# A change to a kernel

A Trainium2 kernel in Tile. Each change is traced through the code before it is run; then its result is given, and at the end why.

## The inputs

From the reference program:

~~~python
D_MODEL = 1024
BATCH = 1
SEQ = 256
DEPTH = 1
EPS = 1e-6
GRID_W = 64
D_MIX = D_MODEL
GLA_HEADS = 4
GLA_DK = 64
GLA_DV = 128
GLA_KEY_WIDTH = GLA_HEADS * GLA_DK
GLA_WIDTH = GLA_HEADS * GLA_DV
GLA_GATE_RANK = 16
GLA_GATE_NORM = 16.0
GLA_CHUNK = 64
ATT_HEADS = 8
ATT_KV_HEADS = 2
ATT_HEAD_DIM = 64
ATT_WIDTH = ATT_HEADS * ATT_HEAD_DIM
ATT_KV_WIDTH = ATT_KV_HEADS * ATT_HEAD_DIM
Q_BLOCK = 128
ROPE_THETA = 10000.0
N_GROUPS = 8
EXPERTS_PER_GROUP = 8
N_EXPERTS = N_GROUPS * EXPERTS_PER_GROUP
TOP_K = 2
D_EXPERT = 512
MOE_BLOCK = 128
IN_SIZES = (GLA_KEY_WIDTH, GLA_KEY_WIDTH, GLA_WIDTH, GLA_WIDTH,
            GLA_GATE_RANK, GLA_GATE_RANK,
            ATT_WIDTH, ATT_KV_WIDTH, ATT_KV_WIDTH)
D_IN = 2336
N_MEM = 256
NORM_EPS = 1e-6
NEG_INF = -1e30
MIX_WIDTH = D_MODEL
MOBA_WIDTH = MIX_WIDTH // 2
RET_WIDTH = MIX_WIDTH - MOBA_WIDTH
MOBA_HEAD_DIM = 64
MOBA_HEADS = MOBA_WIDTH // MOBA_HEAD_DIM
MOBA_BLOCK = 256
MOBA_TOPK = 3
MOBA_Q_BLOCK = 32
def setup_inputs(seed=0):
    out = dict(first_inputs(seed))
    for name, value in second_inputs(seed + 1).items():
        if name != "x":
            out[name + "_2"] = value
    return out
def setup_inputs(seed=0):
    import zlib
    import numpy as np
    out = dict(_drawn_inputs(seed))
    spreads = {}
    factors = {'gla_up_fwd_bias': 2.936,
     'gla_out_gain': 3.78,
     'q_norm_gain': 2.859,
     'k_norm_gain': 2.768,
     'b_group': 4.863,
     'b_expert': 5.897,
     'att_out_gain': 4.025,
     'norm2_gain': 2.816}
    for name, (base, spread) in spreads.items():
        noise = np.random.default_rng([zlib.crc32(name.encode()), seed]).standard_normal(out[name].shape)
        drawn = base * np.exp(spread * noise) if base else spread * noise
        out[name] = __import__('jax').numpy.asarray(drawn.astype(out[name].dtype))
    for name, factor in factors.items():
        out[name] = (out[name] * factor).astype(out[name].dtype)
    return out
~~~

## The kernel

This version passes the check below. Parts that the changes do not touch are left out, as marked.

~~~python
import numpy as np
from contextlib import ExitStack
import concourse.bass as bass
import concourse.tile as tile
from concourse import mybir
F32 = mybir.dt.float32
F32R = mybir.dt.float32r
I32 = mybir.dt.int32
U32 = mybir.dt.uint32
AF = mybir.ActivationFunctionType
ALU = mybir.AluOpType
AX = mybir.AxisListType
# ... lines 13 to 18 left out
    same = (s // 64) == (t // 64)
# ... lines 20 to 34 left out
    ss = np.stack([-sin, sin], -1).reshape(256, 64)
# ... lines 36 to 69 left out
class Stream:
    def __init__(self, tc, specs, look):
        self.tc, self.nc, self.look = tc, tc.nc, look
        self.parts = None
        self.tiles, self.units, self.raws, self.out = [], [], {}, {}
        for ap, K, N, ku, plain in specs:
            for k0 in range(0, K, K if plain else ku):
                self.units.append((len(self.tiles), k0, K if plain else ku, N, plain))
            self.tiles.append((ap, K, N, ku))
        self.limit, self.stop = len(self.units), len(self.tiles)
        self.nload = self.nsplit = self.pos = 0
        self.live, self.taken = {}, None
        self.regions, self.pool, self.most = [], None, 0
        self.pieces = lambda i: 1
    def unit_of(self, tile):
        return next((i for i, u in enumerate(self.units) if u[0] == tile), len(self.units))
    def region(self, pool, blocks, until):
        t = pool.tile([128, blocks, 2048], F32, name=f"raw{len(self.regions)}")
        self.regions.append([t, [True] * blocks, until])
# ... lines 89 to 91 left out
    def place(self, t):
# ... lines 93 to 95 left out
        for r in self.regions:
            found, i = [], 0
            while t < r[2] and len(found) < runs and i + n <= len(r[1]):
                if all(r[1][i:i + n]):
                    found.append(i)
# ... lines 101 to 151 left out
    def split(self, upto, pinned=False):
        nc = self.nc
        while self.nsplit < min(upto, self.limit):
# ... lines 155 to 159 left out
            else:
                hi, lo = self.parts(self.nsplit, kn, N)
                a = nc.scalar.activation(hi, w, AF.Copy)
                b = nc.vector.tensor_tensor(out=lo, in0=w, in1=hi.bitcast(F32), op=ALU.subtract)
# ... lines 164 to 166 left out
                self.out[self.nsplit] = (hi, lo)
# ... lines 168 to 182 left out
class Kern:
# ... lines 184 to 196 left out
    def sumsq(self, pool, x, j, tag):
        ss = pool.tile([128, 1], F32, tag=tag + "ss", name=tag + "ss")
        self.nc.scalar.activation(j, x, AF.Square, accum_out=ss)
        return ss
    def square(self, ss, x, j, n, scale=1.0 / 32):
        self.nc.scalar.activation(j[:, 512 * n:512 * n + 512], x, AF.Square, scale=scale, accum_out=ss[:, n:n + 1])
# ... lines 203 to 209 left out
    def bank(self, tag="p", name="pt"):
        return self.psum.tile([128, 512], F32, tag=tag, name=name, bufs=4 if tag == "p" else 1)
    def banks(self, a, name):
        return [self.bank(f"{a}{i}", f"{name}{i}") for i in range(2)]
    def split_ps(self, hi, lo, ps):
        self.nc.scalar.activation(hi, ps, AF.Copy)
        self.nc.vector.tensor_tensor(out=lo, in0=ps, in1=hi.bitcast(F32), op=ALU.subtract)
# ... lines 217 to 223 left out
    def to_feature(self, x, dst_hi, dst_lo, tt, kmajor=False, groups=(0, 1)):
        ts = slice(tt * 128, tt * 128 + 128)
        for g in groups:
            ks = slice(4 * g, 4 * g + 4)
            self.split_ps(dst_hi[:, ks, ts], dst_lo[:, ks, ts], self.turned(x, g, kmajor))
# ... lines 229 to 233 left out
    def mm3(self, ah, al, k, hi, lo, tt, po, N, first, last):
        nc = self.nc
        kn = hi.shape[1]
        for q in range(kn):
            a_h = ah[:, k + q, tt * 128:tt * 128 + 128]
            a_l = al[:, k + q, tt * 128:tt * 128 + 128]
            for n0 in range(0, N, 512):
                o = po[n0 // 512] if isinstance(po, (list, tuple)) else po
                w = min(512, N - n0)
                h, l = hi[:, q, n0:n0 + w], lo[:, q, n0:n0 + w]
# ... lines 244 to 246 left out
    def dense(self, ah, al, kof, outs, N, first, last):
        hi, lo = self.st.next()
        for tt, po in enumerate(outs):
            self.mm3(ah, al, kof, hi, lo, tt, po, N, first, last)
# ... lines 251 to 256 left out
    def phase_a(self):
# ... lines 258 to 268 left out
        x, xn = self.h, self.xn
# ... lines 270 to 288 left out
        for i, n in enumerate(("q_norm_gain", "k_norm_gain")):
# ... lines 290 to 303 left out
        for g in range(2):
            gs = slice(4 * g, 4 * g + 4)
            for tt in range(2):
                ts = slice(tt * 128, tt * 128 + 128)
                t = T.tile([128, 4, 128], F32, tag="s2", bufs=3, name="t")
# ... lines 309 to 312 left out
        for tt in range(2):
            j = A.tile([128, 1024], F32, tag="la", name="junk")
            ss = self.sumsq(T, x[:, tt, :], j, "x")
            r.append(self.rstd(T, ss, 1, 1.0 / 1024, "x"))
            t = T.tile([128, 1], F32, tag="r8", name="r8")
            nc.vector.tensor_scalar(t, r[tt], 0.125, None, op0=ALU.mult)
            r8.append(t)
        zat = self.zat = A.tile([128, 2, 672], F32, tag="zat", name="zat")
        av = self.av = A.tile([128, 2, 128], F32, name="av")
        self.mixed = [xn[:, tt, :] for tt in range(2)]
        def proj(N, *dst):
            ps = self.banks("y", "pp")
            self.dense_in(N, (uh, ul), ps)
            for tt in range(2):
                for d, o, f, s in dst:
                    w = d.shape[-1]
                    nc.scalar.activation(d[:, tt, :], ps[tt][:, o:o + w], f, scale=s[tt])
        proj(512, (zat[:, :, 0:512], 0, AF.Copy, r))
        proj(288, (zat[:, :, 512:672], 0, AF.Copy, r), (av, 160, AF.Copy, r))
# ... lines 332 to 335 left out
        proj(512, (qk[:, :, 0:256], 0, AF.Copy, r8), (qk[:, :, 256:512], 256, AF.Copy, r))
        self.gqa(qT, kT, ag, 0)
        gv = A.tile([128, 2, 512], F32, tag="gv", name="gv")
        proj(512, (gv, 0, AF.Copy, r))
# ... lines 340 to 342 left out
        for tt in range(2):
# ... lines 344 to 349 left out
        for tt in range(2):
            self.to_feature(self.mixed[tt], mh, ml, tt, kmajor=True, groups=(1,))
        self.gla(la, qk, gv, gg, og)
        self.py = [self.banks(t, "py") for t in ("y", "g")]
# ... lines 354 to 357 left out
        for tt in range(2):
# ... lines 359 to 373 left out
    def gqa_prep(self):
# ... lines 375 to 377 left out
        for tt in range(2):
            x = zat[:, tt, 32:672]
            x3 = x.rearrange("p (h d) -> p h d", d=64)
            sq = T.tile([128, 640], F32, tag="x10", name="sq", bufs=1)
            ss = T.tile([128, 10], F32, tag="ss10", name="ss10")
            nc.scalar.activation(sq, x, AF.Square)
            nc.vector.tensor_reduce(ss, sq.rearrange("p (h d) -> p h d", d=64), AX.X, ALU.add)
            r = self.rstd(T, ss, 10, 1.0 / 64, "qk")
            xn = T.tile([128, 10, 64], F32, tag="x10", name="xn10", bufs=1)
            nc.vector.tensor_tensor(out=xn, in0=x3, in1=r[:, :, None].to_broadcast([128, 10, 64]), op=ALU.mult)
            t1 = A.tile([128, 10, 64], F32, tag="gg", name="t10")
            t2 = A.tile([128, 10, 64], F32, tag="gv", name="u10")
            for i, hs in ((0, slice(0, 8)), (1, slice(8, 10))):
                nh = hs.stop - hs.start
                nc.vector.tensor_tensor(out=t1[:, hs, :], in0=xn[:, hs, :],
                                        in1=self.cg[:, tt, i:i + 1, :].to_broadcast([128, nh, 64]), op=ALU.mult)
                for a in range(2):
                    nc.vector.tensor_tensor(out=t2[:, hs, a::2], in0=xn[:, hs, 1 - a::2],
                                            in1=self.sg[:, tt, i:i + 1, a::2].to_broadcast([128, nh, 32]), op=ALU.mult)
            nc.vector.tensor_tensor(out=t1[:, 0:8, :], in0=t1[:, 0:8, :], in1=t2[:, 0:8, :], op=ALU.add)
            kd = T.tile([128, 2, 2, 64], F32, tag="x10", name="kd", bufs=1)
# ... lines 399 to 405 left out
            nc.scalar.activation(qT[:, :, ts], ps.rearrange("p (j t) -> p j t", j=4), AF.Copy)
# ... lines 407 to 411 left out
    def gqa(self, qT, kT, ag, tt):
# ... lines 413 to 416 left out
        for pair in ((0, 2), (1, 3), (4, 6), (5, 7)):
            ps = self.bank()
            b = 64 * (pair[0] % 2)
            for i, h in enumerate(pair):
# ... lines 421 to 424 left out
            P = T.tile([128, 2, 256], F32, tag="s2", bufs=3, name="P")
            for i, h in enumerate(pair):
                nc.scalar.activation(P[:, i, :], ps[:, i * 256:i * 256 + 256], AF.Exp, bias=m[:, i:i + 1],
                                     accum_out=sums[:, h:h + 1])
# ... lines 429 to 433 left out
            PT = T.tile([128, 512], F32, tag="s2", bufs=3, name="PT")
            nc.vector.tensor_copy(PT, pt)
            for i, h in enumerate(pair):
# ... lines 437 to 442 left out
        o = T.tile([128, 8, 64], F32, tag="s2", bufs=3, name="oatt")
        nc.vector.tensor_tensor(out=o, in0=po, in1=rs[:, :, None].to_broadcast([128, 8, 64]), op=ALU.mult)
        o = o.rearrange("p h d -> p (h d)")
        sq = T.tile([128, 640], F32, tag="x10", name="sqo", bufs=1)[:, 0:512]
        ss = self.sumsq(T, o, sq, "o")
        r = self.rstd(T, ss, 1, 1.0 / 512, "o")
        nc.vector.scalar_tensor_tensor(self.mixed[tt][:, 512:1024], o, r, ag, op0=ALU.mult, op1=ALU.mult)
    def decay(self, up, zT):
        nc, c, A, T = self.nc, self.c, self.A, self.TA
        la = A.tile([128, 2, 512], F32, tag="la", name="la")
        for tt in range(2):
# ... lines 454 to 458 left out
        for tt in range(2):
            nc.tensor.matmul(ps[tt], zT[:, tt * 128:tt * 128 + 128], up, start=True, stop=True)
            nc.scalar.activation(e[:, tt, :], ps[tt], AF.Abs)
        nc.scalar.activation(e, e, AF.Exp, scale=-1.0)
        nc.scalar.activation(e, e, AF.Ln, bias=1.0)
        for tt in range(2):
            nc.vector.scalar_tensor_tensor(la[:, tt, :], ps[tt], 0.0, e[:, tt, :], op0=ALU.min, op1=ALU.subtract)
        self.dump("la", la)
        return la
    def gla(self, la, qk, gv, gg, og):
# ... lines 469 to 473 left out
        S = A.tile([128, 2, 2, 256], F32, tag="qT", name="S")
# ... lines 475 to 477 left out
        for tt in range(2):
# ... lines 479 to 481 left out
            nc.scalar.activation(k3[:, tt, :], o3[:, 0:256], AF.Exp, scale=1.0 / 16)
# ... lines 483 to 491 left out
        for tt in range(2):
# ... lines 493 to 495 left out
            for j in range(2):
# ... lines 497 to 503 left out
                nc.scalar.activation(E[:, j, 0:256], pd[:, 0:256], AF.Exp, scale=1.0 / 16)
                nc.scalar.activation(E[:, j, 256:384], pd[:, 384:512], AF.Exp, scale=1.0 / 16)
                nc.scalar.activation(E[:, j, 384:512], pd[:, 0:128], AF.Exp, scale=-1.0 / 16)
                nc.scalar.activation(E[:, j, 512:640], pd[:, 384:512], AF.Exp, scale=-1.0 / 16)
                nc.scalar.activation(E[:, j, 640:768], pd[:, 256:384], AF.Exp, scale=1.0 / 16)
                nc.scalar.activation(q3[:, tt, j, :], o3, AF.Exp, scale=1.0 / 16)
            ps = self.bank()
            for i in range(4):
                nc.tensor.transpose(ps[:, i * 128:i * 128 + 128], qk[:, tt, i * 128:i * 128 + 128], c("ident"))
            for j in range(2):
                for o, col in ((0, j), (384, 2 + j)):
                    ev = E[:, j, o:o + 384].rearrange("p (n t) -> p n t", n=3)
                    nc.vector.tensor_tensor(out=ev, in0=ev,
                                            in1=ps[:, None, col * 128:col * 128 + 128].to_broadcast([128, 3, 128]),
                                            op=ALU.mult)
                nc.vector.tensor_tensor(out=q3[:, tt, j, :], in0=q3[:, tt, j, :], in1=ps[:, j * 128:j * 128 + 128],
                                        op=ALU.mult)
            W = T.tile([128, 512], F32, tag="s2", bufs=3, name="W")
            for par in range(2):
                b = slice(64 * par, 64 * par + 64)
                p1, p2 = self.bank(), self.bank()
                for j in range(2):
                    for d, (ko, qo) in enumerate(((384, 0), (512, 256))):
                        nc.tensor.matmul(p1[:, (2 * d + j) * 128:(2 * d + j) * 128 + 128], E[b, j, ko:ko + 128],
                                         E[b, j, qo:qo + 128], start=True, stop=True, skip_group_check=True)
                    nc.tensor.matmul(p2[:, j * 128:j * 128 + 128], E[b, j, 640:768], E[b, j, 128:256],
                                     start=True, stop=True, skip_group_check=True)
                avw = AB[:, 0, :].rearrange("p (j a t) -> p j a t", j=2, a=2)[:, :, par, :]
                bv = AB[:, 1, :].rearrange("p (j a t) -> p j a t", j=2, a=2)[:, :, par, :]
                p1v = p1.rearrange("p (d j t) -> p d j t", d=2, j=2)
                p2v = p2[:, 0:256].rearrange("p (j t) -> p j t", j=2)
                nc.vector.copy_predicated(avw, mf, p1v[:, 0])
                nc.vector.copy_predicated(bv, mb, p1v[:, 1])
                nc.scalar.activation(avw[0:64, :, 64:128], p2v[0:64, :, 64:128], AF.Copy)
                nc.scalar.activation(avw[64:128, :, 0:64], p2v[64:128, :, 0:64], AF.Copy)
                nc.vector.tensor_tensor(out=W.rearrange("p (j a t) -> p j a t", j=2, a=2)[:, :, par, :], in0=avw, in1=bv,
                                        op=ALU.add)
            po = self.bank()
            for j in range(2):
                nc.tensor.matmul(po[:, 256 * j:256 * j + 256], q3[:, tt, j, :], S[:, tt, j, :],
                                 start=(j == 0), stop=False, skip_group_check=True)
            for h in range(4):
                hs = slice(128 * h, 128 * h + 128)
                nc.tensor.matmul(po[:, hs], W[:, hs], gv[:, tt, hs], start=False, stop=(h == 3), skip_group_check=True)
            o = self.mixed[tt][:, 0:512]
            o4 = o.rearrange("p (h e) -> p h e", h=4)
            sq = T.tile([128, 640], F32, tag="x10", name="sqg", bufs=1)[:, 0:512]
            nc.scalar.activation(sq, po, AF.Square)
            ss = T.tile([128, 4], F32, tag="ss4", name="ss4")
            nc.vector.tensor_tensor(out=o, in0=gg[:, tt, :], in1=po, op=ALU.mult)
            nc.vector.tensor_reduce(ss, sq.rearrange("p (h e) -> p h e", h=4), AX.X, ALU.add)
            r = self.rstd(T, ss, 4, 1.0 / 128, "g4")
            nc.vector.tensor_tensor(out=o4, in0=o4, in1=r[:, :, None].to_broadcast([128, 4, 128]), op=ALU.mult)
    def by_tile(self, acts, outs):
        n = len(acts)
        units = [self.st.next(n - 1 - i) for i in range(n)]
        for tt, po in enumerate(outs):
            for b in range(2):
                self.by_bank(acts, units, tt, b, po[b])
    def by_bank(self, acts, units, tt, b, po):
        nc, n = self.nc, len(acts)
        ts, bs = slice(tt * 128, tt * 128 + 128), slice(512 * b, 512 * b + 512)
        for i, ((ah, al, k), (hi, lo)) in enumerate(zip(acts, units)):
            a_h, a_l, h, l = ah[:, k, ts], al[:, k, ts], hi[:, 0, bs], lo[:, 0, bs]
            nc.tensor.matmul(po, a_h, h, start=False, stop=False)
            nc.tensor.matmul(po, a_h, l, start=False, stop=False)
            nc.tensor.matmul(po, a_l, h, start=False, stop=(i == n - 1))
    def phase_r(self):
        nc, io, c, st, Ap = self.nc, self.io, self.c, self.st, self.Ap
        h, xn, g2 = self.h, self.xn, self.g2
        M = self.M = self.pool("M", 2, "right")
        E1 = self.E1 = self.pool("E1", 1, "right")
        mh, ml, py = self.mh, self.ml, self.py
        wr = M.tile([128, 8, 72], F32, name="wr", bufs=1)
        rb = M.tile([128, 72], F32, name="rb", bufs=1)
        self.row(rb[:, 0:8], io["b_group"][0], nc.gpsimd)
        self.row(rb[:, 8:72], io["b_expert"][0], nc.gpsimd)
        nc.gpsimd.dma_start(wr[:, :, 0:8], io["w_group"][0].rearrange("(k p) g -> p k g", k=8))
        nc.gpsimd.dma_start(wr[:, :, 8:72], io["w_expert"][0].rearrange("(k p) g -> p k g", k=8))
        ss = [M.tile([128, 2], F32, name=f"ss{tt}", bufs=1) for tt in range(2)]
        acts = [(mh, ml, i) for i in range(4)]
# ... lines 585 to 591 stand in the diff
        mg, me, fg, fe = (kt(n, 8) for n in ("mg", "me", "fg", "fe"))
        ig, ie = (kt(n, 8, dt=U32) for n in ("ig", "ie"))
        o1, o2, sel, key, g64 = self.o1, self.o2, self.sel, self.key, self.g64 = [
            kt(n, 64) for n in ("o1", "o2", "sel", "key", "g64")]
        eg = kt("eg", 8)
        gs, d = kt("gs"), kt("d")
        p1, p2 = self.p1, self.p2 = kt("p1"), kt("p2")
        gl = lg[:, :, 0:8]
        slots = c("slots")
        pl, pc = self.banks("y", "pl"), self.bank()
        tt_, stt, ts_ = nc.vector.tensor_tensor, nc.vector.scalar_tensor_tensor, nc.vector.tensor_scalar
        rr = []
        def halves(n):
            return slice(512 * n, 512 * n + 512)
# ... lines 606 to 612 stand in the diff
            for k in range(4 * n, 4 * n + 4):
                nc.tensor.matmul(pl[tt][:, 0:72], xT[:, k, tt * 128:tt * 128 + 128], wr[:, k, :],
                                 start=(k == 0), stop=(k == 7), skip_group_check=True)
# ... lines 616 to 632 stand in the diff
        def best(x, m, i, f):
            nc.vector.max(out=m, in_=x)
            nc.vector.max_index(out=i, in_max=m, in_values=x)
            nc.vector.tensor_copy(f, i)
        def grouped(tt):
            best(gl[:, tt], mg[:, tt], ig[:, tt], fg[:, tt])
        def chosen(tt):
            ts_(pen[:, tt], slots[:, 0:8], fg[:, tt, 0:1], -1e30, op0=ALU.not_equal, op1=ALU.mult)
            tt_(out=v[:, tt].rearrange("p (g e) -> p g e", g=8), in0=lg[:, tt, 8:72].rearrange("p (g e) -> p g e", g=8),
                in1=pen[:, tt, :, None].to_broadcast([128, 8, 8]), op=ALU.add)
            best(v[:, tt], me[:, tt], ie[:, tt], fe[:, tt])
            ts_(o1[:, tt], slots[:, 0:64], fe[:, tt, 0:1], None, op0=ALU.is_equal)
            stt(sel[:, tt], slots[:, 0:64], fe[:, tt, 1:2], o1[:, tt], op0=ALU.is_equal, op1=ALU.add)
        bf = c("before")
        S0 = M.tile([128, 2, 256], F32R, tag="S", name="S0", bufs=1)
        self.S0 = S0.bitcast(F32)
        pg = self.pg = [b.rearrange("p (k s) -> p k s", k=2) for b in self.banks("g", "pg") + [self.bank(), self.bank()]]
        def ranked(tt):
            o = pc[:, 64 * tt:64 * tt + 64]
            nc.tensor.matmul(o, bf[:, 0:128], sel[:, tt], start=True, stop=(tt == 0), skip_group_check=True)
            if tt:
                nc.tensor.matmul(o, bf[:, 128:256], sel[:, 0], start=False, stop=True, skip_group_check=True)
        def placed(tt):
            stt(key[:, tt], pc[:, 64 * tt:64 * tt + 64], 1.0, sel[:, tt], op0=ALU.add, op1=ALU.mult)
            self.onehot(0, S0, (tt,))
        with self.tc.manual_schedule():
            for tt in range(2):
                self.to_feature(self.mixed[tt], mh, ml, tt, kmajor=True, groups=(0,))
            units += [st.next(3 - i) for i in range(4)]
            st.limit = self.marks[1]
            st.region(E1, 2, self.until(FALLBACK_AT + 1))
            st.fill()
            self.by_bank(acts, units, 0, 0, py[0][0])
            self.by_bank(acts, units, 0, 1, py[0][1])
            added(0, 0)
            added(0, 1)
            self.by_bank(acts, units, 1, 0, py[1][0])
            turned(0, 0)
            added(1, 0)
# ... lines 672 to 679 stand in the diff
            self.e2 = st.regions[-1][0]
            st.fill()
            logits(0, 0)
            turned(1, 0)
# ... lines 684 to 692 stand in the diff
            ranked(0)
            scaled(1)
# ... lines 695 to 706 stand in the diff
                                 skip_group_check=True)
            nc.vector.tensor_reduce(d[:, 0:1], pc[:, 128:192], AX.X, ALU.max)
            nc.vector.tensor_copy(self.maxcount, d[:, 0:1])
        def gates():
            tt_(out=eg, in0=gl, in1=mg[:, :, 0:1].to_broadcast([128, 2, 8]), op=ALU.subtract)
            tt_(out=d, in0=me[:, :, 1], in1=me[:, :, 0], op=ALU.subtract)
            nc.scalar.activation(eg, eg, AF.Exp)
            nc.scalar.activation(d, d, AF.Exp)
            nc.vector.tensor_reduce(gs, eg, AX.X, ALU.add)
            stt(p1, d, 1.0, gs, op0=ALU.add, op1=ALU.mult)
            nc.vector.reciprocal(p1, p1)
            tt_(out=p2, in0=d, in1=p1, op=ALU.mult)
            tt_(out=o2, in0=sel, in1=o1, op=ALU.subtract)
            tt_(out=g64, in0=o1, in1=p1[:, :, None].to_broadcast([128, 2, 64]), op=ALU.mult)
            tt_(out=v, in0=o2, in1=p2[:, :, None].to_broadcast([128, 2, 64]), op=ALU.mult)
            tt_(out=g64, in0=g64, in1=v, op=ALU.add)
        self.keys = keys
        self.gates = gates
    def until(self, e):
        return self.first_tile + self.tile_of[e]
    def onehot(self, g, S, tts=(0, 1)):
        for tt in tts:
            self.nc.vector.tensor_tensor(out=S[:, tt].rearrange("p (e s) -> p e s", e=8),
                                         in0=self.c("slots")[:, None, 1:33].to_broadcast([128, 8, 32]),
                                         in1=self.key[:, tt, 8 * g:8 * g + 8, None].to_broadcast([128, 8, 32]),
                                         op=ALU.is_equal)
    def gathered(self, S, pg, tt, ks=range(8)):
        for k in ks:
            b = pg[k // 2 % len(pg)]
            self.nc.tensor.matmul(b[:, k % 2, :], self.xn[:, tt, k::8], S[:, tt], start=(tt == 0 and k % 2 == 0),
                                  stop=(tt == 1), skip_group_check=True)
    def evacuated(self, xs, pg, k0):
        for i, p in enumerate(pg):
            o = xs[:, k0 + 2 * i:k0 + 2 * i + 2]
            if i % 2:
                self.nc.vector.tensor_copy(o, p)
            else:
                self.nc.scalar.activation(o, p, AF.Copy)
    def up_gate(self, xs, w, bank="p"):
        r, (a, b) = w
        lo, d = min(a, b), abs(a - b)
        ps = self.bank(bank)
        for k in range(8):
            for j in range(4):
                self.nc.tensor.matmul(ps[32 * j:32 * j + 32, 0:256], xs[:, k, :],
                                      self.pair(r, lo, d, 512 * k + 128 * j, 128), start=(k == 0), stop=(k == 7),
                                      skip_group_check=True)
        g, u = ps[:, 0:128], ps[:, 128:256]
        return (g, u) if a < b else (u, g)
    def pair(self, r, lo, d, o, n):
        i = o // 2048
        return r[:, lo + i:lo + i + d + 1:d, o % 2048:o % 2048 + n]
    def gated(self, g, u):
        nc, M = self.nc, self.M
        sg = M.tile([128, 128], F32, tag="sg", name="sg")
        hp = M.tile([128, 4, 32], F32, tag="hp", name="hp")
        hT = M.tile([128, 4, 32], F32, tag="hT", name="hT")
        nc.scalar.activation(sg, g, AF.Silu)
        nc.vector.tensor_tensor(out=hp.rearrange("p m q -> p q m"), in0=u.rearrange("p (q m) -> p q m", m=4),
                                in1=sg.rearrange("p (q m) -> p q m", m=4), op=ALU.mult)
        nc.vector.transpose(hT.rearrange("p m s -> p (m s)"), hp.rearrange("p m q -> p (m q)"))
        return hT
    def down(self, hT, r, ys, e, bank="p"):
        nc = self.nc
        py = self.bank(bank)
        for m in range(4):
            for q in range(4):
                nc.tensor.matmul(py[32 * q:32 * q + 32, 0:256], hT[:, m, :], r[:, m, 256 * q:256 * q + 256],
                                 start=(m == 0), stop=(m == 3), skip_group_check=True)
        o = slice(32 * (e % 4), 32 * (e % 4) + 32)
        for q in range(4):
            nc.vector.tensor_copy(ys[o, 256 * q:256 * q + 256], py[32 * q:32 * q + 32, 0:256])
    def turned_back(self, Sg, b):
        nc = self.nc
        ST = self.M.tile([128, 256], F32, tag="ST", name="ST")
        pt = self.bank()
        for tt in range(2):
            nc.tensor.transpose(pt[:, tt * 128:tt * 128 + 128], Sg[:, tt, 128 * b:128 * b + 128], self.c("ident"))
        nc.vector.tensor_copy(ST, pt[:, 0:256])
        return ST
    def scatter(self, ys, ST):
        nc, h = self.nc, self.h
        for tt in range(2):
            pa = self.banks("y", "pa")
            for n in range(2):
                ns = slice(512 * n, 512 * n + 512)
                nc.tensor.matmul(pa[n], ST[:, tt * 128:tt * 128 + 128], ys[:, ns], start=True, stop=True)
                o = h[:, tt, ns]
                nc.vector.tensor_tensor(out=o, in0=pa[n], in1=o, op=ALU.add)
    def experts(self):
        nc, M, st = self.nc, self.M, self.st
        def new(tag, *shape, bufs=2):
            return M.tile([128] + list(shape), F32, tag=tag, name=tag, bufs=bufs)
        xs = new("xs", 8, 256)
        self.evacuated(xs, self.pg, 0)
        S, Sg, nxt, ys, wait = self.S0, None, None, None, []
        for e in range(64):
            g, i = divmod(e, 8)
            if i == 0 and e:
                xs, nxt = nxt, None
            if i % 4 == 0:
                ys = new("ys", 1024)
            gu = self.up_gate(xs[:, :, 32 * i:32 * i + 32], st.next(), "y0" if e == 63 else "p")
# ... lines 810 to 817 left out
            if i == 1:
                Sg = new("Sg", 2, 256, bufs=1)
                nc.vector.tensor_tensor(out=Sg.rearrange("p t (e s) -> p t e s", e=8),
# ... lines 821 to 823 left out
            if i in (2, 6):
                ST = self.turned_back(Sg, i // 4)
            if g < 7:
                if i == 3:
                    S = new("S", 2, 256, bufs=1)
                    self.onehot(g + 1, S)
                if i in (5, 6):
                    if i == 5:
                        nxt = new("xs", 8, 256)
                    ks = range(4 * (i - 5), 4 * (i - 5) + 4)
                    pg = [b.rearrange("p (k s) -> p k s", k=2) for b in self.banks("g", "pg")]
                    for tt in range(2):
                        self.gathered(S, pg, tt, ks)
                    self.evacuated(nxt, pg, ks[0])
# ... lines 838 to 848 left out
            if e == 63:
                return self.last_expert(hT, ys, ST)
            self.down(hT, st.next(), ys, e)
            st.release()
            if i % 4 == 3:
                wait.append((ys, ST))
# ... lines 855 to 864 left out
    def last_gains(self):
        nc, io = self.nc, self.io
        self.row(self.xn[:, 0, :], io["final_gain"], nc.gpsimd)
        g = self.M.tile([8, 2, 128], F32, tag="S", name="g", bufs=1)
# ... lines 869 to 877 left out
    def others(self, banks):
        for b in banks:
# ... lines 880 to 885 left out
            self.pT.append(p)
    def last_expert(self, hT, ys, ST):
        nc, M, st, h = self.nc, self.M, self.st, self.h
        pT = self.pT
        self.down(hT, st.next(), ys, 63, "y1")
# ... lines 891 to 895 left out
        for k in range(8):
            nc.tensor.matmul(pT[k // 2][:, k % 2, :], ys[:, k * 128:k * 128 + 128], ST, start=False, stop=True,
                             skip_group_check=True)
        for b in range(4):
            ks = (2 * b, 2 * b + 1)
            for k in ks:
                nc.scalar.activation(hh[:, k, :], pT[b][:, k % 2, :], AF.Copy, scale=self.gcol[:, k:k + 1])
            for k in ks:
                nc.vector.scalar_tensor_tensor(hl[:, k, :], pT[b][:, k % 2, :], self.gcol[:, k:k + 1],
                                               hh[:, k, :].bitcast(F32), op0=ALU.mult, op1=ALU.subtract)
            if b != 2:
                st.split(C0 + 2 + min(b, 2))
        def back(tt):
            for n in range(2):
                ns = slice(512 * n, 512 * n + 512)
                pa = self.bank()
                nc.tensor.matmul(pa, ST[:, tt * 128:tt * 128 + 128], ys[:, ns], start=True, stop=True)
# ... lines 913 to 922 left out
        H, j = self.H, self.xn[:, 1, :]
        ss, r = [], []
        for t in "xn":
            for tt in range(2):
                ss.append(self.sumsq(H, h[:, tt, :], j, f"{t}{tt}"))
                r.append(self.rstd(H, ss[-1], 1, 1.0 / 1024, f"{t}{tt}"))
            if t == "x":
                for tt in range(2):
                    nc.vector.scalar_tensor_tensor(h[:, tt, :], h[:, tt, :], r[tt], self.xn[:, 0, :], op0=ALU.mult,
                                                   op1=ALU.mult)
                    st.split(C0 + 7 + tt)
        self.rr, self.rr8 = [], []
        for tt in range(2):
            a, b = (H.tile([128, 1], F32, name=f"{n}{tt}") for n in ("rr", "rr8"))
            nc.vector.tensor_tensor(out=a, in0=r[tt], in1=r[2 + tt], op=ALU.mult)
            nc.vector.tensor_scalar(b, a, 0.125, None, op0=ALU.mult)
            self.rr.append(a)
            self.rr8.append(b)
# ... lines 941 to 944 left out
        for tt in range(2):
            self.nc.scalar.activation(self.mqk[:, tt, 512:1024], self.second[tt], AF.Copy, scale=self.rr[tt])
    def parts_c(self):
# ... lines 948 to 950 left out
        def parts(i, kn, N):
            return tuple(PC.tile([128, kn, N], F32R, tag=t, name=f"{t}{i}") for t in ("hi", "lo"))
        self.st.parts = parts
    def open_c(self):
# ... lines 955 to 957 left out
        self.close(self.M, self.RG)
# ... lines 959 to 961 left out
        for tt in range(2):
            self.nc.scalar.activation(self.mqk[:, tt, 0:512], self.first[tt], AF.Copy, scale=self.rr8[tt])
        st.pool, st.most, st.stop = R, RAW - 4, len(st.tiles)
        st.fill()
    def pool(self, name, bufs, side="left"):
        return self.tc.alloc_tile_pool(name=name, bufs=bufs, side=side, reuse_waits="tile")
# ... lines 968 to 970 left out
    def setup(self, ctx):
        tc, nc, io = self.tc, self.nc, self.io
        self.psum = ctx.enter_context(tc.tile_pool(name="ps", bufs=4, space=PSUM))
        K = self.K = ctx.enter_context(tc.tile_pool(name="K", bufs=1))
        self.h = K.tile([128, 2, 1024], F32, name="h")
        self.xn = K.tile([128, 2, 1024], F32, name="xn")
# ... lines 977 to 983 left out
        for i, f in enumerate((specs_a, specs_m, specs_c)):
            for ap, K, N, ku in f(io):
                n = K // 2 if K * N > 2048 and i != 1 else K
                for k in range(0, K, n):
                    specs.append((ap if n == K else ap[:, k:k + n], n, N, min(n, ku), i == 1))
            marks.append(len(specs))
# ... lines 990 to 999 left out
    def fallback(self):
        tc, nc, c, io, h, xn = self.tc, self.nc, self.c, self.io, self.h, self.xn
# ... lines 1002 to 1007 left out
        def new(tag, *shape, bufs=1):
            return F.tile([128] + list(shape), F32, tag=tag, name=tag, bufs=bufs)
        def load(w, e, kn):
            t = new("fw", 2, kn, bufs=2)
            return t, lambda k0: nc.sync.dma_start(
                t, w[bass.ds(e, 1), :, k0:k0 + 2, :].rearrange("o p k f -> (o p) k f"))
        with tc.If(most > cap):
            base, at, x = new("base", 1), new("at", 2, 2), new("x", 64)
            for tt in range(2):
                for i, o in enumerate((self.o1, self.o2)):
                    nc.vector.scalar_tensor_tensor(x, c("slots")[:, 0:64], 256.0, self.key[:, tt], op0=ALU.mult,
                                                   op1=ALU.add)
# ... lines 1020 to 1022 left out
            with tc.For_i(0, 64, 1) as e:
                with tc.For_i(0, 2, 1):
                    S, Sg, place = new("S", 2, n), new("Sg", 2, n), new("place", n)
                    nc.vector.tensor_scalar(place, c("slots")[:, 1:n + 1], base, None, op0=ALU.add)
                    for tt in range(2):
# ... lines 1028 to 1030 left out
                        nc.vector.tensor_scalar(Sg[:, tt], S[:, tt], self.p1[:, tt:tt + 1], None, op0=ALU.mult)
                        nc.vector.scalar_tensor_tensor(Sg[:, tt], t, self.p2[:, tt:tt + 1], Sg[:, tt], op0=ALU.mult,
                                                       op1=ALU.add)
                        nc.vector.tensor_tensor(out=S[:, tt], in0=S[:, tt], in1=t, op=ALU.add)
                    xs = new("xs", 8, n)
                    for k in range(8):
                        ps = self.bank()
                        for tt in range(2):
                            nc.tensor.matmul(ps[:, 0:n], xn[:, tt, k::8], S[:, tt], start=(tt == 0), stop=(tt == 1))
                        nc.vector.tensor_copy(xs[:, k], ps[:, 0:n])
                    sb = []
                    for w in (G, U):
                        ps = self.bank()
                        for q in range(4):
                            t, go = load(w, e, 512)
                            go(2 * q)
                            for k in range(2):
                                nc.tensor.matmul(ps[0:n, :], xs[:, 2 * q + k, :], t[:, k, :],
                                                 start=(q == 0 and k == 0), stop=(q == 3 and k == 1))
                        s = new("fu" if sb else "fg", 512)
                        nc.scalar.activation(s[0:n], ps[0:n], AF.Copy if sb else AF.Silu)
                        sb.append(s)
# ... lines 1053 to 1066 left out
                    ys = new("ys", 1024)
                    for b in range(2):
                        nc.vector.tensor_copy(ys[0:n, 512 * b:512 * b + 512], py[b][0:n])
                    for tt in range(2):
                        ps = self.bank()
                        nc.tensor.transpose(ps[0:n, 0:128], Sg[:, tt], c("ident"))
                        ST = new("ST", 128)
                        nc.vector.tensor_copy(ST[0:n], ps[0:n, 0:128])
                        for b in range(2):
                            pa = self.bank()
                            nc.tensor.matmul(pa, ST[0:n], ys[0:n, 512 * b:512 * b + 512], start=True, stop=True)
# ... lines 1078 to 1097 left out
        for tt in range(2):
            nc.gpsimd.dma_start(self.mv[:, tt, :], io["mem_2"][0, tt * 128:tt * 128 + 128, :])
    def mem_norm(self, tt):
        nc, M, x = self.nc, self.M, self.mv[:, tt, :]
        j = self.mk[:, 0:4, :].rearrange("p k t -> p (k t)")
        ss = self.sumsq(M, x, j, "m")
        r = self.rstd(M, ss, 1, 1.0 / 1024, "m")
# ... lines 1105 to 1131 left out
    def residual(self, acts, py, dh, dl, gp, gpn, xg, dense, out):
        nc, T, x, st = self.nc, self.T, self.h, self.st
        halves = [slice(0, 512), slice(512, 1024)]
# ... lines 1135 to 1138 left out
        j = T.tile([128, 1024], F32, tag="junk", name="junk", bufs=1)
        ss = [T.tile([128, 2], F32, tag="xs2", name="xs2") for tt in range(2)]
        r, pv = [], {}
        def square(tt, n):
            self.square(ss[tt], py[tt][n], j, n)
        def scaled(tt, n, to, g):
            nc.vector.scalar_tensor_tensor(to, py[tt][n], r[tt], g[:, halves[n]], op0=ALU.mult, op1=ALU.mult)
        def added(tt, n):
            o = t[tt][:, halves[n]]
            nc.vector.tensor_tensor(out=o, in0=xg[:, tt, halves[n]], in1=o, op=ALU.add)
        def high(tt, n):
            pv[tt, n] = self.turned(t[tt], n)
            nc.scalar.activation(dh[:, 4 * n:4 * n + 4, ts[tt]], pv[tt, n], AF.Copy)
        def low(tt, n):
            o = slice(4 * n, 4 * n + 4)
            nc.vector.tensor_tensor(out=dl[:, o, ts[tt]], in0=pv[tt, n], in1=dh[:, o, ts[tt]].bitcast(F32),
                                    op=ALU.subtract)
        def update(tt):
            for n in range(2):
                scaled(tt, n, t[tt][:, halves[n]], gp)
            nc.vector.tensor_tensor(out=x[:, tt, :], in0=x[:, tt, :], in1=t[tt], op=ALU.add)
        def factor(tt):
            ss = self.sumsq(T, x[:, tt, :], j, "n")
            out.append(self.rstd(T, ss, 1, 1.0 / 1024, "n"))
        with self.tc.manual_schedule():
            for tt in range(2):
                for n in range(2):
                    self.by_bank(acts, units, tt, n, py[tt][n])
                    square(tt, n)
                r.append(self.rms_of(T, ss[tt], "x"))
                for n in range(2 - tt):
                    scaled(tt, n, t[tt][:, halves[n]], gpn)
                    added(tt, n)
            high(0, 0)
            high(0, 1)
            self.warm(5)
            low(0, 0)
            scaled(1, 1, t[1][:, halves[1]], gpn)
            high(1, 0)
            self.warm(2)
            low(1, 0)
# ... lines 1180 to 1182 left out
            low(0, 1)
            high(1, 1)
            update(0)
            low(1, 1)
            st.look = 4
            for i, _ in enumerate(dense):
# ... lines 1189 to 1198 left out
        for tt in range(2):
# ... lines 1200 to 1205 left out
    def phase_c(self):
# ... lines 1207 to 1215 left out
        rr, rr8 = self.rr, self.rr8
# ... lines 1217 to 1220 left out
        def proj(*dst, ps=None):
# ... lines 1222 to 1224 left out
            for tt in range(2):
                for d, o, f, s in dst:
                    w = d.shape[-1]
                    nc.scalar.activation(d[:, tt, :], ps[tt][:, o:o + w], f, scale=s[tt])
        def turned(g, hi, lo):
            for tt in range(2):
                ts = slice(tt * 128, tt * 128 + 128)
                self.split_ps(hi[:, :, ts], lo[:, :, ts], self.turned(self.mix[tt], g))
        self.moba_prep(mqk, mqT, mkT)
        proj((mv, 0, AF.Copy, rr))
        self.moba(mqT, mkT, mv, 0)
        proj((rqk[:, :, 0:256], 0, AF.Copy, rr), (rqk[:, :, 256:512], 256, AF.Copy, rr8))
        self.moba(mqT, mkT, mv, 1)
        ret = self.retain_prep(rqk)
        proj((rv, 0, AF.Copy, rr))
        xg = self.xn
# ... lines 1241 to 1243 left out
        for tt in range(2):
            o = slice(tt * 128, tt * 128 + 128)
            self.split_ps(m1[:, 0, :, o], m1[:, 1, :, o], self.mix[tt][:, 0:512].rearrange("p (j t) -> p j t", j=4))
        proj((rg, 0, AF.Silu, rr))
        for tt in range(2):
            o = self.mix[tt][:, 512:1024]
            nc.vector.tensor_tensor(out=o, in0=o, in1=rg[:, tt, :], op=ALU.mult)
        for tt in range(2):
# ... lines 1252 to 1260 left out
        py = [self.banks(t, "py") for t in ("y", "g")]
# ... lines 1262 to 1270 left out
        def scores(hd):
# ... lines 1272 to 1280 left out
            for tt in range(2):
                nc.vector.tensor_tensor(out=m[:, tt:tt + 1], in0=m[:, tt:tt + 1], in1=rc[tt], op=ALU.mult)
                nc.scalar.activation(P[:, tt, :], ps[:, 256 * tt:256 * tt + 256], AF.Exp, bias=m[:, tt:tt + 1],
                                     scale=rc[tt], accum_out=s[:, tt:tt + 1])
# ... lines 1285 to 1288 left out
        def queries():
            for i in range(2):
                ps = [self.bank(), self.bank()]
                for u, _ in enumerate(self.dense_t(hh, hl, ps, 8, 2, 4)):
                    if i and u in (1,2):
                        Ps.append(scores(len(Ps)))
                    yield
                for b in range(2):
                    o = 4 * i + 2 * b
                    nc.scalar.activation(qT[:, o:o + 2, :], ps[b].rearrange("p (b t) -> p b t", b=2), AF.Copy,
                                         scale=0.0625)
# ... lines 1300 to 1307 left out
        for hd in range(4):
            if len(Ps) < min(4, hd + 2):
                Ps.append(scores(len(Ps)))
# ... lines 1311 to 1329 left out
        py = [self.banks(t, "py") for t in ("y", "g")]
# ... lines 1331 to 1339 left out
        gu.append([self.bank(), self.bank()])
# ... lines 1341 to 1343 left out
        for tt in range(2):
# ... lines 1345 to 1349 left out
        py = [self.banks(t, "py") for t in ("y", "g")]
        rf32 = []
        for tt in range(2):
            t = T.tile([128, 1], F32, tag="rf32", name="rf32")
            nc.vector.tensor_scalar(t, rf[tt], 1.0 / 32, None, op0=ALU.mult)
            rf32.append(t)
        fs = []
        for j in range(12):
            if 1 < j < 11:
                gu.append([self.bank(), self.bank()])
# ... lines 1360 to 1368 left out
            if j < 11:
# ... lines 1370 to 1378 left out
                fs.append((fh, fl))
        for tt in range(2):
            j = T.tile([128, 1024], F32, tag="junk", name="junk", bufs=1)
            t = T.tile([128, 1024], F32, tag="u", name="t")
            ss = T.tile([128, 2], F32, tag="xs2", name="xs2")
            halves = [slice(0, 512), slice(512, 1024)]
            for n, ns in enumerate(halves):
                self.square(ss, py[tt][n], j, n, rf32[tt])
# ... lines 1387 to 1389 left out
            for ns, q in zip(halves, (nc.sync, nc.scalar)):
# ... lines 1391 to 1393 left out
    def dense_t(self, ah, al, ps, K, ku, nb):
        nc = self.nc
        for k0 in range(0, K, ku):
            hi, lo = self.st.next()
            for q in range(ku):
                k = k0 + q
                for w, a in ((hi, ah), (lo, ah), (hi, al)):
                    for b in range(nb):
                        nc.tensor.matmul(ps[b // 2][:, b % 2 * 256:b % 2 * 256 + 256], w[:, q, b * 128:b * 128 + 128],
                                         a[:, k, :], start=(k == 0 and b % 2 == 0 and w is hi and a is ah),
# ... lines 1404 to 1414 left out
    def moba_prep(self, mqk, qT, kT):
        nc, c, T = self.nc, self.c, self.T
        for tt in range(2):
            t1 = T.tile([128, 16, 16], F32, tag="r1", name="r1", bufs=1)
            t2 = T.tile([128, 16, 16], F32, tag="r2", name="r2", bufs=1)
            self.rotate(mqk[:, tt, :].rearrange("p (h d) -> p h d", d=64), t1, t2, "mcos", "msin", tt, 16, 8)
            ts = slice(tt * 128, tt * 128 + 128)
            for a, dst in ((0, qT), (1, kT)):
# ... lines 1423 to 1429 left out
                else:
                    nc.scalar.activation(dst[:, :, ts], pv, AF.Copy)
    def moba(self, qT, kT, mv, tt):
# ... lines 1433 to 1436 left out
        for g in range(2):
            js = (2 * g, 2 * g + 1)
            ps = [self.bank().rearrange("p (j s) -> p j s", j=2) for a in range(2)]
            for i, j in enumerate(js):
# ... lines 1441 to 1445 left out
            for a in range(2):
# ... lines 1447 to 1453 left out
                for i in range(2):
                    nc.scalar.activation(P[:, i, 0:n], ps[a][:, i, 0:n], AF.Exp, bias=m[:, i:i + 1],
                                         accum_out=sums[:, i:i + 1])
# ... lines 1457 to 1467 left out
                PT.append(t)
            for i, j in enumerate(js):
# ... lines 1470 to 1474 left out
        nc.scalar.activation(self.mix[tt][:, 0:512], po.rearrange("p j t -> p (j t)"), AF.Copy)
    def retain_prep(self, rqk):
# ... lines 1477 to 1483 left out
        for tt in range(2):
            t1 = T.tile([128, 8, 64], F32, tag="s1", name="s1", bufs=1)
            t2 = T.tile([128, 8, 64], F32, tag="s2", name="s2", bufs=1)
# ... lines 1487 to 1499 left out
            nc.scalar.activation(qT[:, :, ts], pv[:, 0], AF.Copy)
            nc.vector.tensor_copy(kT[:, :, ts], pv[:, 1])
            if tt:
# ... lines 1503 to 1506 left out
                nc.scalar.activation(qdT, ps[:, 0:256].rearrange("p (j t) -> p j t", j=2), AF.Copy)
# ... lines 1508 to 1522 left out
    def retain(self, ret, rv):
        nc, c, C, T = self.nc, self.c, self.C, self.T
        aT, qdT, kd = ret
        S = C.tile([128, 2, 256], F32, name="S2")
# ... lines 1527 to 1534 left out
        for tt in range(2):
# ... lines 1536 to 1544 left out
            sq = T.tile([128, 512], F32, tag="s1", name="sq", bufs=1)
            nc.scalar.activation(sq, po, AF.Square)
# ... lines 1547 to 1550 left out
            for h in range(4):
                nc.scalar.activation(o[:, h, :], po[:, 128 * h:128 * h + 128], AF.Copy, scale=r[:, h:h + 1])
# ... lines 1553 to 1566 left out
def specs_m(io):
# ... lines 1568 to 1572 left out
    for e in range(64):
        out += [((G[e], U[e]), 8, 512, 8), (D[e], 4, 1024, 4)]
        if e in KV_OF:
            i = KV_OF.index(e)
            out.append((w[:, :, 256 * i:256 * i + 256], 8, 256, 8))
    return out
def specs_c(io):
# ... lines 1580 to 1589 left out
    for j in range(12):
        if j < 11:
            out.append((w[:, :, :, j, :], 8, 512, 2))
        if j:
            out.append((d[:, 2 * j - 2:2 * j, :], 2, 1024, 1))
# ... lines 1595 to 1628 left out
~~~

## The check

Each version is built for the chip and then run in the instruction-level simulator with its race detector on. The run must end, and the outputs must be finite and agree with the reference within bounds. A version can fail by a data race, a semaphore race, a deadlock, NaN or inf, wrong values, a read of memory that it has not written, or a refusal by the build. The simulator fills memory that was never written with NaN and refuses most reads of bytes that still belong to an earlier tile. Tile gives a tile its slot at its first write; tiles of one tag take their slots in the order in which the code first writes them, while other ready work may be reordered; a deadlock over slots is found when the kernel is built.

## Change 1, to the kernel above

~~~diff
--- before.py
+++ after.py
@@ -585,7 +585,7 @@
         units = []
         st.split(self.marks[0] - 1)
         xT = M.tile([128, 8, 256], F32, tag="xs", name="xT")
-        j = M.tile([128, 2, 1024], F32, tag="xs", name="junk2")
+        j = M.tile([128, 512], F32, tag="Sg", name="junk2", bufs=1)
         def kt(name, *shape, dt=F32):
             return M.tile([128, 2] + list(shape), dt, name=name, bufs=1)
         lg, v, pen = kt("lg", 72), kt("v", 64), kt("pen", 8)
@@ -606,7 +606,7 @@
         def added(tt, n):
             tt_(out=h[:, tt, halves(n)], in0=py[tt][n], in1=h[:, tt, halves(n)], op=ALU.add)
             tt_(out=xn[:, tt, halves(n)], in0=h[:, tt, halves(n)], in1=g2[:, halves(n)], op=ALU.mult)
-            self.square(ss[tt], h[:, tt, halves(n)], j[:, tt], n)
+            nc.scalar.activation(j, h[:, tt, halves(n)], AF.Square, scale=1.0 / 32, accum_out=ss[tt][:, n:n + 1])
         def turned(tt, n):
             nc.scalar.activation(xT[:, 4 * n:4 * n + 4, tt * 128:tt * 128 + 128], self.turned(xn[:, tt], n), AF.Copy)
         def logits(tt, n):
@@ -616,17 +616,18 @@
         def scaled(tt):
             stt(lg[:, tt, :], pl[tt][:, 0:72], rr[tt], rb, op0=ALU.mult, op1=ALU.add)
         xp = []
-        def parted(tt):
+        def high(tt):
             if not xp:
                 xp.append(M.tile([128, 2, 1024], F32R, tag="xs", name="xh"))
-            hi, lo = xp[0][:, tt], M.tile([128, 1024], F32R, tag="ys", name="xl")
+            nc.scalar.activation(xp[0][:, tt], xn[:, tt], AF.Copy, scale=rr[tt])
+        def low(tt):
+            lo = M.tile([128, 1024], F32R, tag="ys", name="xl")
             nc.scalar.activation(xn[:, tt], xn[:, tt], AF.Copy, scale=rr[tt])
-            nc.scalar.activation(hi, xn[:, tt], AF.Copy)
-            nc.gpsimd.tensor_tensor(out=lo, in0=xn[:, tt], in1=hi.bitcast(F32), op=ALU.subtract)
-            xp.append((hi, lo))
-        def gathered(tt, ks):
-            for k in ks:
-                for i, x in enumerate(xp[1 + tt]):
+            nc.gpsimd.tensor_tensor(out=lo, in0=xn[:, tt], in1=xp[0][:, tt].bitcast(F32), op=ALU.subtract)
+            xp.append(lo)
+        def gathered(tt):
+            for i, x in enumerate((xp[0][:, tt], xp[1 + tt])):
+                for k in range(8):
                     nc.tensor.matmul(pg[k // 2][:, k % 2, :], x[:, k::8], S0[:, tt],
                                      start=(tt == 0 and k % 2 == 0 and i == 0), stop=(tt == 1 and i == 1),
                                      skip_group_check=True)
@@ -672,8 +673,8 @@
             self.by_bank(acts, units, 1, 1, py[1][1])
             turned(0, 1)
             rr.append(self.rms_of(M, ss[0], "x0"))
+            high(0)
             added(1, 1)
-            parted(0)
             self.close(Ap, self.X)
             E2 = self.E2 = self.pool("E2", 1)
             st.region(E2, 6, self.until(KV_AT - 5))
@@ -684,9 +685,11 @@
             logits(0, 1)
             scaled(0)
             turned(1, 1)
+            low(0)
             logits(1, 0)
             rr.append(self.rms_of(M, ss[1], "x1"))
-            parted(1)
+            high(1)
+            low(1)
             grouped(0)
             chosen(0)
             logits(1, 1)
@@ -695,12 +698,12 @@
             grouped(1)
             placed(0)
             self.warm(2)
-            gathered(0, range(8))
+            gathered(0)
             chosen(1)
             ranked(1)
             placed(1)
             self.warm(2)
-            gathered(1, range(8))
+            gathered(1)
         def keys():
             for tt in range(2):
                 nc.tensor.matmul(pc[:, 128:192], bf[:, 128:256], sel[:, tt], start=(tt == 0), stop=(tt == 1),
~~~

### Trace

1. The hunks in order.
 - `junk2` changes from `[128, 2, 1024]` under tag `xs` to `[128, 512]` under tag `Sg` with `bufs=1`.
 - `added` writes its squares to all of `j` with an inline ScalarE instruction, in place of `self.square(..., j[:, tt], n)`.
 - `parted` becomes `high` (writes `xh`, tag `xs`) and `low` (scales `xn`, writes `xl`, tag `ys`). `gathered` loses `ks` and swaps its loops, over the four `pg` banks.
 - `high(0)` now stands before `added(1, 1)`, where `parted(0)` stood after it.
 - `low(0)` moves after `turned(1, 1)`; `high(1)` and `low(1)` stand together where `parted(1)` stood.
 - Both `gathered` calls lose `range(8)`.

2. Shape and space of `j`. The tile has 512 * 4 = 2048 bytes per partition. The later `Sg = new("Sg", 2, 256, bufs=1)` has 2 * 256 * 4 = 2048 bytes, also with one buffer and also from `self.M`. The tag's slot does not grow, and `xs` keeps its 8192-byte size from `xT` and `xs`. Input `h[:, tt, halves(n)]` is 512 wide and so is the output, so the new ScalarE operands match.

3. Does the inline square compute what the helper did? The helper is `activation(j[:, 512 * n:512 * n + 512], x, AF.Square, scale=scale, accum_out=ss[:, n:n + 1])` with scale 1/32. The new line has the same scale and `accum_out=ss[tt][:, n:n + 1]`. Calls (0,0), (0,1), (1,0), (1,1) give four separate statistic columns. Only the dump area is shared: four overwrites by ScalarE, whose queue is strict FIFO, and whose overlapping writes Tile tracks as a WAW on the tile. Nothing reads `j`, so the lost squares do not matter.

4. Slot turns of `xs`, with M's two buffers. First writes are now `xT` in `turned(0, 0)`, `xh` in `high(0)`, then the experts' `xs` in `self.evacuated(xs, self.pg, 0)`. `xT` and `xh` take the two slots with no wait. Is the third held up by something that comes later? It can take the slot of `xT`, whose last reader is `logits(1, 1)`, earlier in the code. The fourth, `nxt`, is written at e = 5 and can take the slot of `xh`, last read by `gathered(1)`. In the old order `xh` had to follow the last use of junk or `xT`; leaving junk under `xs` would have made `high(0)` before `added(1, 1)` dangerous, since both slots were then live. The first hunk removes exactly that.

5. Slot turn of `Sg`. `j` is first written in `added(0, 0)` and last in `added(1, 1)`. The experts' `Sg` is written at i == 1, after the manual block. One slot suffices, with a release that depends only on earlier ScalarE work. No cycle appears in the printed lines; lines 810 to 817 and 821 to 823 are left out.

6. Slot turn of `ys`. `xl` is made in `low(0)` and again in `low(1)`, two tiles for two slots. The experts' first `ys` waits for a reader in `gathered(0)`, which is earlier. The order of first writes is kept.

7. Is `xn` right for each reader? `high(0)` reads `xn[:, 0]`, complete after `added(0, 1)`, and `rr[0]`, appended on the line above. `turned(0, 0)` and `turned(0, 1)` read the unscaled half earlier than `low(0)`. This matters because `scaled(0)` applies `rr[0]` to the logits itself. `turned(1, 0)` and `turned(1, 1)` read `xn[:, 1]`, and `low(1)` scales that half later. `low(0)` rewrites only half 0. `high(1)` comes after `rr.append(... "x1")`, so `rr[1]` exists. Every half is scaled exactly once, and the fallback, which reads `xn[:, tt, k::8]`, still finds the scaled form.

8. Does hi + lo still equal the scaled value? `high` writes the F32R form of `xn * rr` directly; before, the fp32 product was written and then copied to F32R. ScalarE computes in fp32, so the product is the same before the output conversion. `low` then writes the fp32 product and subtracts `xp[0][:, tt].bitcast(F32)`, the value actually stored. Even a differently rounded hi would be made up by lo. The hazard would be scaling before `high` reads; `high(tt)` precedes `low(tt)` in both cases, and the overwrite of `xn` is a WAR that Tile tracks. GpSimd reads two SBUF tensors and writes SBUF, so it touches no PSUM.

9. List indices. After `high(0)`, `xp = [xh]`. After `low(0)`, `xp[1]` is lo of half 0. `high(1)` finds a non-empty list and appends nothing. `low(1)` makes `xp[2]`. `gathered(0)` uses `xp[0][:, 0]` and `xp[1]`; `gathered(1)` uses `xp[0][:, 1]` and `xp[2]`. The pairs agree, and the old tuple form is not read anywhere in the printed phase.

10. The swapped loops and the PSUM bits. Each `pg` bank holds two 256-column fp32 areas, 2048 bytes in all. For tt = 0, i = 0: k = 0 has start=True and clears the bank's bits, then writes columns 0:256; k = 1 has start=False, finds clear bits in 256:512 and overwrites. Middle trip: k = 4 and 5 do the same in bank 2. Last pair: k = 6 and 7 in bank 3. For i = 1 start is False everywhere, so each k adds lo onto hi. Could a later start clear a live partial sum? The condition needs tt == 0 and i == 0, met once per bank, before any other write to that bank. The Trainium skill's page on PSUM allows this idiom: `first_mm` on the first matmul in the bank only, with disjoint columns. tt = 1 adds 16 products, with stop on i = 1. Each area gets four products as before; only the addition order between areas changes.

11. PSUM slots of tag `p`. The banks are first written in the order k = 0, 2, 4, 6, the same order as the old loop. `pc` and the transposes keep their order relative to these. The bodies of `self.turned` and `self.warm` are not printed, and their calls keep their sequence.

12. `self.close(Ap, self.X)`. Accesses moved ahead of it are `high(0)`, in M and K. `low(0)`, moved behind it, touches `xn` from K and `xl` from M, neither closed. `added(1, 1)`, with `g2`, whose pool is not shown, and `py`, still stands before the close.

13. Weighing. No fault was reached. The riskiest new access is the write of `xh` while squares are still to come; it is closed by `j = M.tile([128, 512], F32, tag="Sg", ...)`, which leaves `xs` with two live tiles for two slots. Next is the reordered accumulation, closed by `start=(tt == 0 and k % 2 == 0 and i == 0)`. The forecast is that the version passes.

Verdict before the run: it passes the check (chance of passing: 94 in 100).

### Result

The version passed the check. It also gave the right result on a Trainium2 chip.

## Why change 1 passed

A near version deadlocked:

~~~text
DeadlockException: Deadlock detected!
Tile xh_1198 (needed by I-1199, InstActivation from kernel.py::622) is waiting for a slot of tag 'xs' of pool 'M' (bufs=2); all of that tag's slots are held by junk2_1074, xT_1073.
If the tiles on a line above must be live at the same time, raise bufs= for their tag or give some of them another tag.
  line 1628, in kernel: with tile.TileContext(nc) as tc:
~~~

From that version to this one:

~~~diff
--- before.py
+++ after.py
@@ -586,5 +586,5 @@
         st.split(self.marks[0] - 1)
         xT = M.tile([128, 8, 256], F32, tag="xs", name="xT")
-        j = M.tile([128, 2, 1024], F32, tag="xs", name="junk2")
+        j = M.tile([128, 512], F32, tag="Sg", name="junk2", bufs=1)
         def kt(name, *shape, dt=F32):
             return M.tile([128, 2] + list(shape), dt, name=name, bufs=1)
@@ -607,5 +607,5 @@
             tt_(out=h[:, tt, halves(n)], in0=py[tt][n], in1=h[:, tt, halves(n)], op=ALU.add)
             tt_(out=xn[:, tt, halves(n)], in0=h[:, tt, halves(n)], in1=g2[:, halves(n)], op=ALU.mult)
-            self.square(ss[tt], h[:, tt, halves(n)], j[:, tt], n)
+            nc.scalar.activation(j, h[:, tt, halves(n)], AF.Square, scale=1.0 / 32, accum_out=ss[tt][:, n:n + 1])
         def turned(tt, n):
             nc.scalar.activation(xT[:, 4 * n:4 * n + 4, tt * 128:tt * 128 + 128], self.turned(xn[:, tt], n), AF.Copy)
~~~

In this order the easiest break is `high(0)`, whose write to `xh` comes before `added(1, 1)`. Tag `xs` of pool `M` has two slots. At that point `xT` is live, because `turned(1, 0)`, `turned(1, 1)` and all `logits` calls are still to come. In the near version `junk2` held the other slot until the square of `added(1, 1)`. So `xh` waited for a slot that only later work frees. The message says exactly this: `xh_1198` waits and the holders are `junk2_1074, xT_1073`.

The line that keeps this version right is `j = M.tile([128, 512], F32, tag="Sg", name="junk2", bufs=1)`, so `xs` holds only `xT` and `xh` here. The deadlock rule comes from the message: tiles live together need separate slots.

The new home fits. `j` and the experts' `Sg` are 2048 bytes each, and `Sg` is written only after the block that uses `j`. The direct `nc.scalar.activation(j, ...)` goes with it: the helper's slice `512 * n` would overrun a 512-column tile at n = 1. The sums stay apart in `ss[tt][:, n:n + 1]`. The near version was stopped at build, so nothing reached a chip.

The trace in hindsight. Step 4 decided it, naming both live `xs` slots and the hunk that frees one. Step 11 is loose to the point of false: under "PSUM slots of tag `p`" it lists "k = 0, 2, 4, 6", but the banks of k = 0 and 2 come from `self.banks("g", "pg")`; only those of k = 4 and 6 are tag `p`. Step 12 is false in "Accesses moved ahead of it are `high(0)`": `parted(0)`, with the hi write, already stood before `self.close(Ap, self.X)`; only the `low` part crossed it. Neither changes the verdict. Steps 5, 11 and 12 rested partly on left-out lines; the pass settles those slot and pool doubts for the check, and the chip run gave the right result.

To carry over. When a tile's first write moves ahead of other work in a manual schedule, list the live tiles of its tag at that point and their last uses against `bufs`; a scratch tile moved to another tag needs a size and lifetime that fit there, and every write must fit its new shape.
